# A change to a kernel

A Trainium2 kernel in raw Bass. Each change is traced through the code before it is run; then its result is given, and at the end why.

## The inputs

From the reference program:

~~~python
D_MODEL = 1024
BATCH = 1
SEQ = 512
DEPTH = 1
DEC_BATCH = 8
DEC_SEQ = 8
PAST_LEN = 1024
PAGE_SIZE = 128
POOL_WIDTH = D_MODEL // 2
POOL_WINDOWS = (2, 4, 8, 16)
POOL_GROUPS = len(POOL_WINDOWS)
POOL_GROUP_WIDTH = POOL_WIDTH // POOL_GROUPS
POOL_STATE = max(POOL_WINDOWS) - 1
HEAD_DIM = 64
N_HEADS = (D_MODEL - POOL_WIDTH) // HEAD_DIM
N_KV = 2
REP = N_HEADS // N_KV
NSA_WIDTH = N_HEADS * HEAD_DIM
KV_WIDTH = N_KV * HEAD_DIM
L_CMP = 32
STRIDE = 16
L_SEL = 64
TOP_N = 16
WINDOW = 512
N_BUCKETS = 32
MAX_DIST = 128
D_FF = ((8 * D_MODEL // 3 + 127) // 128) * 128
IN_WIDTH = POOL_WIDTH + NSA_WIDTH + 6 * KV_WIDTH + 3 * N_HEADS
ALPHA = (2.0 * DEPTH) ** 0.25
BETA = (8.0 * DEPTH) ** -0.25
Q_BLOCK = 64
LN_EPS = 1e-5
NEG = -1e30
kernel_name = "hymba_pool_nsa_macaron_decode_step"
~~~

The reference program's inputs, by name, type and shape:

~~~text
x_prompt: float32 [1, 512, 1024]
x_sample: float32 [8, 8, 1024]
c_prompt: float32 [1, 1024]
c_sample: float32 [8, 1024]
cache_k_cmp: float32 [1, 80, 128, 2, 64]
cache_v_cmp: float32 [1, 80, 128, 2, 64]
cache_k_slc: float32 [1, 80, 128, 2, 64]
cache_v_slc: float32 [1, 80, 128, 2, 64]
page_table: int32 [8, 8]
state_k_win: float32 [1, 8, 512, 2, 64]
state_v_win: float32 [1, 8, 512, 2, 64]
state_pool: float32 [1, 8, 15, 512]
w_ada: float32 [1, 1024, 9216]
b_ada: float32 [1, 9216]
ln_gain: float32 [1, 3, 1024]
ln_bias: float32 [1, 3, 1024]
w_ffn1_in: float32 [1, 1024, 5632]
w_ffn1_out: float32 [1, 2816, 1024]
w_ffn2_in: float32 [1, 1024, 5632]
w_ffn2_out: float32 [1, 2816, 1024]
w_in: float32 [1, 1024, 1816]
w_phi_k1: float32 [1, 2048, 64]
w_phi_k2: float32 [1, 64, 64]
w_phi_v1: float32 [1, 2048, 64]
w_phi_v2: float32 [1, 64, 64]
cmp_pos: float32 [1, 32, 64]
w_pool: float32 [1, 4, 128, 128]
pool_scale: float32 [1, 512]
w_out: float32 [1, 1024, 1024]
rel_bias: float32 [8, 32]
~~~

## The kernel

This version passes the check below. Parts that the changes do not touch are left out, as marked.

~~~python
from contextlib import ExitStack
import numpy as np
import concourse.bass as bass
from concourse import mybir
F32 = mybir.dt.float32
F32R = mybir.dt.float32r
I32 = mybir.dt.int32
ALU = mybir.AluOpType
ACT = mybir.ActivationFunctionType
AX = mybir.AxisListType
P = 128
D = 1024
KT = D // P
TP = 512
NB = 8
NI = 8
TS = NB * NI
T = TP + TS
HT = T // 2
NC = 1 + NB
FF = 2816
FT = FF // P
NH, NG, REP, DH = 8, 2, 4, 64
# ... lines 24 to 27 left out
CP = (TP - LC) // STR + 1
CS = (PAST - LC) // STR + 1
LSEL = 64
NBLK = PAST // LSEL + 1
# ... lines 32 to 44 left out
PHASES = [("setup", 0, 4, 4), ("ffn1_in", 2 * FT, FT, FT), ("ffn1_out", 3 * KT, 4, 4), ("ln0", 0, 1, 1),
          ("w_in", 15, 8, 7), ("w_out", 8, 4, 4), ("ln1", 0, 1, 1), ("ffn2_in", 2 * FT, FT, FT),
          ("ffn2_out", 3 * KT, 4, 4), ("ln2", 0, 1, 1), ("y", 0, 3, 2)]
CH0, SL0 = {}, {}
_c, _s = 0, [0, 0]
for _n, _k, _a, _b in PHASES:
    CH0[_n], SL0[_n] = _c, tuple(_s)
    _c, _s = _c + _k, [_s[0] + _a, _s[1] + _b]
NCHUNK = _c
PV_BADA, PV_G, PV_B, PV_PS = 0, 72, 96, 120
PV_N = 124
# ... lines 56 to 63 stand in the diff
    large = ex + (np.log(n / np.float32(ex)) / np.float32(np.log(MAXD / ex)) * np.float32(NBKT - ex)).astype(np.int32)
    b = np.concatenate([[0], np.where(n < ex, n.astype(np.int32), np.minimum(large, NBKT - 1))])
    return [int(np.argmax(b == k)) for k in range(NBKT)] + [len(b)]
def build(nc, x_prompt, x_sample, c_prompt, c_sample, cache_k_cmp, cache_v_cmp, cache_k_slc, cache_v_slc,
# ... lines 68 to 72 left out
    ds = bass.ds
    with ExitStack() as ctx:
        def sb(name, shape, dt=F32, where=ctx):
            return where.enter_context(nc.sbuf_tensor(name, shape, dt))
        def sem(name):
            return ctx.enter_context(nc.semaphore(name))
        XT = sb("XT", [P, KT, T])
        RAW = sb("RAW", [P, 2, WCH])
        WH = sb("WH", [P, 2, WCH], F32R)
        WL = sb("WL", [P, 2, WCH], F32R)
# ... lines 83 to 89 stand in the diff
        T2 = sb("T2", [P, 2, T])
        RSUM = sb("RSUM", [P, P])
        COV = sb("COV", [P, NBLK])
        JV = sb("JV", [P, NBLK - 3])
        RCN = sb("RCN", [P, PST])
        MU = sb("MU", [P, T])
        RS = sb("RS", [P, T])
        over = ExitStack()
        UH = sb("UH", [P, KT, T], F32R, over)
        UL = sb("UL", [P, KT, T], F32R, over)
        HH = sb("HH", [P, FT, T], F32R, over)
        HL = sb("HL", [P, FT, T], F32R, over)
        over.close()
        AR2N, AR1N = 2 * KT * T, 2 * FT * T
        AR2 = sb("AR2", [P, AR2N])
        AR1 = sb("AR1", [P, AR1N])
        def carve(ar, size, sizes):
# ... lines 107 to 110 left out
            assert at <= size, (at, size)
            return out
        v0 = carve(AR1, AR1N, [("XN", 5 * D), ("CN", D), ("CSL", D), ("PVN", P), ("TAB", NBKT), ("BT", BTW), ("BW", BWW)])
        XN = v0["XN"].rearrange("p (t n) -> p t n", t=5)
        CN, CSL, PVN, TAB, BT, BW = (v0[k] for k in ("CN", "CSL", "PVN", "TAB", "BT", "BW"))
        ps = ctx.enter_context(nc.psum_tensor("ps", [P, 8, 512], F32))
# ... lines 117 to 119 left out
        hi_done = sem("hi_done")
        split_done = sem("split_done")
        chunk_mm = sem("chunk_mm")
# ... lines 123 to 128 stand in the diff
        c_in = sem("c_in")
        vec_in = sem("vec_in")
        x_in = sem("x_in")
# ... lines 132 to 136 left out
        pv_t = sem("pv_t")
# ... lines 138 to 161 left out
        def tile_at(tensor, m):
            return tensor[:, ds(m, 1), :].rearrange("p a (h t) -> p (a h) t", h=2)
        def load_chunk(sp, n, slot, parts, inc_before):
            sp.wait_ge(split_done, n + 1)
            for dst, src in parts:
                sp.dma_start(dst, src).then_inc(raw_full[slot], 16)
# ... lines 168 to 170 left out
        for ph, k, _a2, _b2 in PHASES:
            if k:
                RF0[ph] = tuple(tot)
                for j in range(k):
                    tot[(CH0[ph] + j) % 2] += 16 * DMAS[ph]
        def landed(ph, slot, k):
            return RF0[ph][slot] + 16 * DMAS[ph] * (k + 1)
        def hi(act, n, slot, full):
            act.wait_ge(raw_full[slot], full)
            act.wait_ge(chunk_mm, n + 1)
            nc.scalar.activation(WH[:, slot, :], RAW[:, slot, :], ACT.Copy).then_inc(hi_done, 1)
# ... lines 182 to 202 left out
        def split_args(ph, j, it=None, per=0):
            n = CH0[ph] + j
            slot = n % 2
# ... lines 206 to 214 left out
        def mod_dve(m, i):
# ... lines 216 to 226 left out
            nc.vector.tensor_tensor(us, us, sh, ALU.add).then_inc(u32_ready, 1)
# ... lines 228 to 231 left out
        def mod_hi(act, m, i):
            act.wait_ge(u32_ready, KT * i + m + 1)
            nc.scalar.activation(UH[:, m, :], T2[:, m % 2, :], ACT.Copy).then_inc(uh_done, 1)
# ... lines 235 to 248 left out
        def ln_dve(dve, i, mod):
            dve.wait_ge(stat_mm, i + 1)
            nc.vector.tensor_scalar(tok2(MU[:, :]), psv(0), 1.0 / D, None, ALU.mult).then_inc(slot_free[0], 1)
# ... lines 252 to 255 left out
            nc.vector.tensor_scalar(tok2(RS[:, :]), psv(1), 1.0 / D, EPS, ALU.mult, ALU.add).then_inc(slot_free[1], 1)
            nc.vector.drain()
            dve.sem_inc(var_ready, 1)
# ... lines 259 to 261 left out
            for m in range(KT + 2):
                if m < KT:
                    nc.vector.tensor_tensor(XT[:, m, :], XT[:, m, :], RS[:, :], ALU.mult).then_inc(normed, 1)
# ... lines 265 to 269 left out
        def ln_act(act, i, mod):
            for m in range(KT):
                act.wait_ge(centered, KT * i + m + 1)
                act.wait_ge(sq_used, KT * i + m + 1)
                nc.scalar.activation(T2[:, m % 2, :], XT[:, m, :], ACT.Square).then_inc(sq_ready, 1)
            act.wait_ge(var_ready, i + 1)
            nc.scalar.activation(MU[:, :], RS[:, :], ACT.Sqrt).then_inc(sd_ready, 1)
            for m in range(KT + 1):
                if m < KT:
                    act.wait_ge(normed, KT * i + m + 1)
                    nc.scalar.activation(XT[:, m, :], XT[:, m, :], ACT.Identity,
                                         bias=PV[:, PV_B + 8 * i + m:PV_B + 8 * i + m + 1],
                                         scale=PV[:, PV_G + 8 * i + m:PV_G + 8 * i + m + 1]).then_inc(ln_out, 1)
                if mod is not None and m >= 1:
                    mod_hi(act, m - 1, mod)
        def residual(dve, m, s, gate, count):
            dve.wait_ge(chunk_mm, count)
            g = ADA[:, ds(m + GATE[gate], 1), :]
            buf = T2[:, 0, :]
            nc.vector.tensor_tensor(buf[:, 0:HT].unsqueeze(1), ps[:, 2 * s:2 * s + 1, 0:HT],
                                    g[:, :, 0:1].to_broadcast([P, 1, HT]), ALU.mult)
            nc.vector.tensor_tensor(buf[:, HT:TP].unsqueeze(1), ps[:, 2 * s + 1:2 * s + 2, 0:TP - HT],
                                    g[:, :, 0:1].to_broadcast([P, 1, TP - HT]), ALU.mult)
            nc.vector.tensor_tensor(buf[:, TP:T].rearrange("p (b t) -> p b t", b=NB),
                                    ps[:, 2 * s + 1, TP - HT:HT].rearrange("p (b t) -> p b t", b=NB),
                                    g[:, 0, 1:NC].unsqueeze(2).to_broadcast([P, NB, NI]),
                                    ALU.mult).then_inc(slot_free[s], 1)
            nc.vector.drain()
            nc.vector.scalar_tensor_tensor(out=XT[:, ds(m, 1), :], in0=XT[:, ds(m, 1), :], scalar=ALPHA,
                                           in1=buf.unsqueeze(1), op0=ALU.mult, op1=ALU.add)
            nc.vector.drain()
            nc.vector.tensor_tensor(RS[:, :].unsqueeze(1), RS[:, :].unsqueeze(1), XT[:, ds(m, 1), :], ALU.add)
        def ffn_pe(pe, i):
            a, b = f"ffn{i}_in", f"ffn{i}_out"
            pe.wait_ge(u_split, KT * (1 if i == 1 else 4))
# ... lines 305 to 328 stand in the diff
                for j in range(4):
                    in_act(act, i, a, it, j, split_args(a, j + 1, it, 4))
            for j in range(4):
# ... lines 332 to 346 stand in the diff
                nc.scalar.activation(tok2(MU[:, :]), psv(0), ACT.Silu).then_inc(slot_free[0], 1)
# ... lines 348 to 353 stand in the diff
            if j % 2 == 1:
                dve.wait_ge(slot_free[0], SL0[a][0] + 2 + it * 2 + j // 2)
                dve.wait_ge(chunk_mm, CH0[a] + it * 4 + (j + 3))
                dve.wait_ge(hl_done, FT * (i - 1) + 1 + f)
                nc.vector.tensor_tensor(tok2(T2[:, 0, :]), tok2(MU[:, :]), psv(1), ALU.mult).then_inc(slot_free[1], 1)
                dve.wait_ge(hh_done, FT * (i - 1) + 1 + f)
                nc.vector.tensor_tensor(HL[:, ds(f, 1), :], T2[:, 0, :].unsqueeze(1),
                                        HH[:, ds(f, 1), :].bitcast(F32), ALU.subtract).then_inc(hl_done, 1)
        def ffn_dve(dve, i):
            a, b = f"ffn{i}_in", f"ffn{i}_out"
            with dve.Fori(0, FT // 2 - 1) as it:
                for j in range(4):
                    n, s, _f = split_args(a, j + 1, it, 4)
                    in_dve(dve, i, a, it, j, (n, s))
            for j in range(4):
# ... lines 369 to 376 stand in the diff
                for s in range(2):
                    for c in range(3):
                        nx = nxts(3 * s + c)
                        if nx:
                            lo(dve, nx[0], nx[1])
                    residual(dve, it * 2 + s, s, 0 if i == 1 else 2, CH0[b] + it * 6 + (3 * s + 2 + 3))
                nc.vector.drain()
            with dve.Fori(0, KT // 2 - 1) as it:
                out_body(it, lambda j: split_args(b, j + 1, it, 6))
            out_body(KT // 2 - 1, lambda j: (lambda q: split_args(*q) if q else None)(
# ... lines 387 to 392 stand in the diff
            w2v = w2[0].rearrange("(k p) n -> p k n", p=P)
            def body(it):
                for j in range(4):
                    slot = (CH0[a] + j) % 2
                    col = (it * 2 + j // 2) * P + (j % 2) * FF
# ... lines 398 to 411 stand in the diff
                    k0, nk = sum(OUTK[:c]), OUTK[c]
# ... lines 413 to 441 stand in the diff
                               ("G", 4096), ("CB", 1024), ("PCX", 1024), ("ONAT", 2048)])
        QT = v1["QT"].rearrange("p (m t) -> p m t", m=15)
        NAT = v1["NAT"].rearrange("p (t n) -> p t n", t=5)
# ... lines 445 to 450 left out
        def win_parts(slot, c0, c1):
            wv = w_in[0].rearrange("(k p) n -> p k n", p=P)
            dst = RAW[:, slot, :].rearrange("p (k n) -> p k n", k=KT)
            return [(dst[:, :, 0:64], wv[:, :, c0]), (dst[:, :, 64:128], wv[:, :, c1])]
# ... lines 455 to 460 left out
        def attn_sp(sp):
            a = "w_in"
            n0 = CH0[a]
            with sp.Fori(0, 2) as it:
                for j in range(2):
                    c = (it * 2 + j) * P
                    load_chunk(sp, it * 2 + (n0 + j), (n0 + j) % 2, win_parts((n0 + j) % 2, ds(c, 64), ds(c + 64, 64)), None)
            with sp.Fori(0, 2) as it:
                for j in range(2):
                    c = (it * 2 + j) * 64 + 512
                    load_chunk(sp, it * 2 + (n0 + 4 + j), (n0 + j) % 2,
                               win_parts((n0 + j) % 2, ds(c, 64), ds(c + 256, 64)), None)
            with sp.Fori(0, 3) as it:
                for j in range(2):
                    c = (it * 2 + j) * P + 1024
                    load_chunk(sp, it * 2 + (n0 + 8 + j), (n0 + j) % 2, win_parts((n0 + j) % 2, ds(c, 64), ds(c + 64, 64)), None)
            wv = w_in[0].rearrange("(k p) n -> p k n", p=P)
            slot = n0 % 2
            dst = RAW[:, slot, :].rearrange("p (k n) -> p k n", k=KT)
            load_chunk(sp, n0 + 14, slot, [(dst[:, :, 12 * q:12 * q + 12], wv[:, :, 1792 + 12 * q:1804 + 12 * q])
                                           for q in range(2)], None)
            n0 = CH0["w_out"]
            wo = w_out[0]
            def out_load(q, j):
                slot = (n0 + j) % 2
                cols = ds((q + j) * P, P)
                dst = RAW[:, slot, :].rearrange("p (k n) -> p k n", k=KT)
                load_chunk(sp, q + (n0 + j), slot,
                           [(dst[:, 0:4, :], wo[0:512, cols].rearrange("(k p) n -> p k n", p=P))]
# ... lines 490 to 506 left out
            sp.wait_ge(ada_mm, 2 + 72)
# ... lines 508 to 529 left out
            with sp.Fori(0, 4) as it:
                sp.wait_ge(sk_t, it * 6 + 6)
                for b in range(2):
                    for j in range(NPG):
                        page = sp.value_load(IX[0:1, ds(it * 16 + (b * NPG + j), 1)], min_val=0, max_val=79)
                        sp.dma_start(KSN[:, b, j, :], cache_k_slc[0, ds(page, 1)].rearrange("a p g d -> (a p) (g d)")).then_inc(ksn_full, 16)
                    sp.dma_start(KWN[:, b], state_k_win[0, ds(it * 2 + b, 1)].rearrange("a (j p) g d -> p (a j) (g d)", p=P)).then_inc(kwn_full, 16)
                sp.wait_ge(o_t, 4)
                sp.wait_ge(sav_done, it + 1)
                for b in range(2):
                    sp.dma_start(VWN[:, b], state_v_win[0, ds(it * 2 + b, 1)].rearrange("a (j p) g d -> p (a j) (g d)", p=P)).then_inc(vwn_full, 16)
# ... lines 541 to 543 left out
        def attn_pool(pool):
# ... lines 545 to 607 left out
            with pool.Fori(0, 4) as it:
# ... lines 609 to 612 left out
                nc.gpsimd.tensor_copy(KTW[:, :, WIN:WIN + NI],
                                      QT[:, MKW, ds(it * 16 + TP, 16)].rearrange("p (b i) -> p b i", b=2)).then_inc(sq_copy, 1)
                pool.wait_ge(sav_done, it + 1)
                for b in range(2):
                    for j in range(NPG):
                        page = pool.value_load(IX[0:1, ds(it * 16 + (b * NPG + j), 1)], min_val=0, max_val=79)
                        pool.dma_start(VSN[:, b, j, :], cache_v_slc[0, ds(page, 1)].rearrange("a p g d -> (a p) (g d)")).then_inc(vsn_full, 16)
                nc.gpsimd.tensor_copy(VCSS[0:CS], VCN[0:CS, ds(it * 2, 2), :])
                nc.gpsimd.tensor_copy(VNWS[0:NI], VNW[0:NI, ds(it * 2, 2)]).then_inc(sv_copy, 1)
# ... lines 622 to 626 left out
        def attn_pe(pe):
# ... lines 628 to 649 left out
            nc.tensor.transpose(ps[:, 5, 0:LP], POSN[0:LP, :], IDN[0:LP, 0:LP]).then_inc(pos_t, 1)
# ... lines 651 to 686 left out
            for t in range(4):
                for h in range(NH):
                    g, r = h // REP, h % REP
                    o = r * P + g * DH
                    mm = nc.tensor.matmul(ps[:, 4 + t, o:o + DH], PTC[32 * t:32 * t + 32, h, :],
                                          VCP[32 * t:32 * t + 32, g * DH:(g + 1) * DH], start=True, stop=True,
                                          tile_position=(32 * t, 0))
# ... lines 694 to 747 left out
            with pe.Fori(0, 4) as it:
# ... lines 749 to 766 left out
                nc.tensor.transpose(ps[:, 6, 0:P], SX[:, XC0:XC0 + P], IDN[:, :]).then_inc(sct, 1)
# ... lines 768 to 814 left out
                nc.tensor.transpose(ps[:, 6, 256:384], OW[:, :], IDN[:, :]).then_inc(so_t, 1)
# ... lines 816 to 821 left out
        def attn_act(act):
            a = "w_in"
            def evac(m, s, scale, n):
                act.wait_ge(chunk_mm, n + 3)
                dst = QT[:, ds(m, 1), :].rearrange("p a (h t) -> p (a h) t", h=2)
                nc.scalar.activation(dst, psv(s), ACT.Copy, scale=scale).then_inc(slot_free[s], 1)
            for m0, its, scale in ((0, 2, 1.0), (4, 2, QSC), (8, 3, 1.0)):
                with act.Fori(0, its) as it:
                    for j in range(2):
                        n, slot, full = split_args(a, m0 + j + 1, it, 2)
# ... lines 832 to 834 left out
            act.wait_ge(chunk_mm, CH0[a] + 14 + 3)
            nc.scalar.activation(tok2(QT[0:24, MG, :]), ps[0:24, 0:2, 0:HT], ACT.Sigmoid).then_inc(slot_free[0], 1)
            act.drain()
            act.sem_inc(win_done, 15)
            for k, (t, tiles, dst) in enumerate(NATG):
                if k % 2 == 0:
                    n = P if t < 4 else TS
                    act.wait_ge(nat_t, k + 1)
                    nc.scalar.activation(dst[0:n], ps[0:n, k % 4, 0:len(tiles) * P], ACT.Copy).then_inc(nat_a, 1)
            act.wait_ge(ix_in, 16)
            act.wait_ge(gn_t, 1)
            nc.scalar.activation(GN.rearrange("p c h t -> p (c h) t"),
                                 ps[:, 4, 0:P].rearrange("p (t n) -> p n t", t=4)[:, 0:24, :], ACT.Copy).then_inc(gn_ready, 1)
            act.wait_ge(spn_t, 1)
            nc.scalar.activation(EXS.rearrange("p g b t -> p (g b t)"), ps[:, 6, 0:480], ACT.Copy).then_inc(exs_ready, 1)
# ... lines 850 to 858 left out
            nc.scalar.activation(G[:, 0:4, :], GS[:, :, ::-1], ACT.Copy).then_inc(rev_done, 1)
# ... lines 860 to 871 left out
            nc.scalar.activation(WBI[:, :], AWF[:, 1032:1032 + WIN + NI][:, ::-1], ACT.Copy).then_inc(rev_done, 1)
            act.wait_ge(cpt, 1)
            nc.scalar.activation(PTC[:, 0:4, :].rearrange("p h n -> p (h n)"), ps[:, 2, :], ACT.Copy).then_inc(cpt_a, 1)
            with act.Fori(0, REP) as it:
                for i in range(16):
# ... lines 877 to 881 left out
                    if i % 2 == 1:
# ... lines 883 to 886 left out
                        nc.scalar.activation(PT[:, 0, 0:nk], ps[:, 4, 0:nk], ACT.Copy).then_inc(pt_a, 1)
            for r in range(2):
                act.wait_ge(o_t, r + 1)
                nc.scalar.activation(QT[:, 4 + r, 0:TP], ps[:, r, :], ACT.Copy).then_inc(o_a, 1)
            for g in range(4):
                act.wait_ge(pm_mm, g + 1)
                b = 4 + 2 * (g % 2)
                nc.scalar.activation(tok2(QT[:, g, :]), ps[:, b:b + 2, 0:HT], ACT.Copy,
                                     scale=PV[:, PV_PS + g:PV_PS + g + 1]).then_inc(pm_done, 1)
            with act.Fori(0, 4) as it:
                def keys(k):
                    act.wait_ge(sk_t, it * 6 + (k + 7))
                    dst = KTS[:, k // 2, 0:512] if k < 4 else KTW[:, 0, 0:512]
                    nc.scalar.activation(dst, ps[:, 4, :], ACT.Copy).then_inc(sk_a, 1)
# ... lines 901 to 909 left out
                nc.scalar.activation(SPC[0:CS, :], ps[0:CS, 6, 0:P], ACT.Copy).then_inc(spc_ev, 1)
# ... lines 911 to 914 left out
                nc.scalar.activation(SPT[:, 0:512], ps[:, 4, :], ACT.Copy).then_inc(sp_a, 1)
# ... lines 916 to 919 left out
                nc.scalar.activation(SPT[:, 1024:1536], ps[:, 4, :], ACT.Copy).then_inc(sp_a, 1)
# ... lines 921 to 930 left out
            for m in range(KT):
                nc.scalar.activation(UH[:, m, :], QT[:, m, :], ACT.Copy).then_inc(uh_done, 1)
            for j in range(8):
                hi(act, *split_args(*next_chunk("w_out", j)))
        def attn_dve(dve):
            a = "w_in"
            for j in range(15):
                n, slot, _f = split_args(*next_chunk(a, j))
                lo(dve, n, slot)
            for k, (t, tiles, dst) in enumerate(NATG):
                if k % 2 == 1:
                    n = P if t < 4 else TS
                    dve.wait_ge(nat_t, k + 1)
                    nc.vector.tensor_copy(dst[0:n], ps[0:n, k % 4, 0:len(tiles) * P]).then_inc(nat_d, 1)
# ... lines 945 to 975 left out
            nc.vector.scalar_tensor_tensor(out=v1["PCX"][:, :], in0=v1["CB"][:, :], scalar=BIG / 10, in1=v1["PCX"][:, :],
                                           op0=ALU.is_lt, op1=ALU.mult).then_inc(cp_ready, 1)
# ... lines 978 to 983 left out
            for t in range(4):
                dve.wait_ge(ocm, t + 1)
                nc.vector.tensor_tensor(ONAT[:, t, :].rearrange("p (r g n) -> p r g n", r=REP, g=NG),
                                        ps[:, 4 + t, :].rearrange("p (r g n) -> p r g n", r=REP, g=NG),
                                        WC[:, :, t].rearrange("p (g r) -> p r g", g=NG).unsqueeze(3).to_broadcast([P, REP, NG, DH]),
                                        ALU.mult).then_inc(on_init, 1)
            nc.vector.drain()
            with dve.Fori(0, REP) as it:
                dve.wait_ge(s_mm, it * 16 + 1)
                nc.vector.tensor_copy(QS.unsqueeze(1), QT[:, ds(it + 4, 1), 0:TP]).then_inc(qs_ready, 1)
# ... lines 994 to 1007 left out
                def combine(g):
# ... lines 1009 to 1014 left out
                    nc.vector.tensor_tensor(TMPO, ps[:, 6 + g, :].rearrange("p (c t n) -> p c t n", c=2, t=4),
                                            WGT[:, g].unsqueeze(3).to_broadcast([P, 2, 4, DH]), ALU.mult).then_inc(comb[g], 1)
# ... lines 1017 to 1029 left out
            dve.sem_inc(on_done, 1)
# ... lines 1031 to 1040 left out
            with dve.Fori(0, 4) as it:
                def keys(k):
                    dve.wait_ge(sk_t, it * 6 + (k + 7))
                    dst = KTS[:, k // 2, 512:1024] if k < 4 else KTW[:, 1, 0:512]
                    nc.vector.tensor_copy(dst, ps[:, 5, :]).then_inc(sk_d, 1)
# ... lines 1046 to 1057 left out
                nc.vector.scalar_tensor_tensor(out=cx, in0=cx, scalar=TINY, in1=cx, op0=ALU.is_ge, op1=ALU.mult).then_inc(spc_n, 1)
# ... lines 1059 to 1104 left out
                nc.vector.tensor_tensor(OW[:, 0:DH], OW[:, 0:DH], SO[:, 2], ALU.add).then_inc(ow_ready, 1)
# ... lines 1106 to 1111 left out
            for j in range(8):
                n, slot, _f = split_args(*next_chunk("w_out", j))
# ... lines 1114 to 1116 left out
            dve.sem_inc(sum_ready, 1)
# ... lines 1118 to 1121 left out
        PM = v2["PM"].rearrange("p (v g l n) -> p v g l n", v=2, g=NG, l=LP)
# ... lines 1123 to 1131 left out
        KTS = v3["KTS"].rearrange("p (b t) -> p b t", b=2)
        KTW = v3["KTW"].rearrange("p (b t) -> p b t", b=2)
# ... lines 1134 to 1230 left out
        def page_load(eng, pool_in, kv, b, first, j):
            page = eng.value_load(IX[0:1, ds((first + b) * NPG + j, 1)], min_val=0, max_val=79)
            eng.dma_start(PG[64 * (j % 2):64 * (j % 2) + 64, b, j // 2, :],
                          pool_in[0, ds(page, 1)].rearrange("a (t q) g d -> (a t) (q g d)", q=2)).then_inc(pg_full[b], 16)
# ... lines 1235 to 1269 left out
        def prompt_blocks(eng, kv):
            for g in range(NG):
                for q in range(2):
                    src = QT[64 * g:64 * g + 64, MKC + kv, :]
                    src = bass.AP(src.tensor, src.offset + q, [list(src.ap[0]), [2, LP], [STR, CP]])
                    dst = PM[64 * q:64 * q + 64, kv, g, :, 0:CP]
                    if kv:
                        nc.scalar.activation(dst, src, ACT.Copy)
                    else:
                        nc.vector.tensor_copy(dst, src)
            for g in range(NG):
                if kv:
                    nc.scalar.activation(PM[:, kv, g, :, CP], ps[:, 5, 0:LP], ACT.Copy).then_inc(pm_ready, 1)
                else:
                    nc.vector.tensor_copy(PM[:, kv, g, :, CP], ps[:, 5, 0:LP]).then_inc(pm_ready, 1)
        def compress_evac(eng, kv, q):
            for half in range(2):
                for b in range(4):
                    n = 8 * kv + 4 * half + b
# ... lines 1289 to 1291 left out
                    for g in range(NG):
                        dst = KT8[64 * q:64 * q + 64, g, 4 * half + b, :]
                        src = ps[64 * g:64 * g + 64, 2 * (b % 2) + q, :]
                        if q == 0:
                            ev = nc.scalar.activation(dst, src, ACT.Copy)
                        else:
                            ev = nc.vector.tensor_copy(dst, src)
# ... lines 1299 to 1302 left out
        def compress_gelu(act, kv):
            act.wait_ge(pconv, kv + 1)
            act.wait_ge(conv_done, kv + 1)
            nc.scalar.activation(BV[:, kv:kv + 1], ps[:, 6 + kv, CP:CP + 1], ACT.Copy)
# ... lines 1307 to 1314 left out
        def _(sp):
            sp.dma_start(CN[0:1, :], c_prompt).then_inc(c_in, 16)
            sp.dma_start(CN[1:NC, :], c_sample).then_inc(c_in, 16)
            for at, src in ((PV_BADA, b_ada[0].rearrange("(t p) -> t p", p=P)),
# ... lines 1319 to 1321 left out
                sp.dma_start(PVN[at:at + src.shape[0], :], src).then_inc(vec_in, 16)
            for t in range(4):
                sp.dma_start(XN[:, t, :], x_prompt[0, t * P:(t + 1) * P, :]).then_inc(x_in, 16)
# ... lines 1325 to 1333 stand in the diff
            YN = AR1[:, 0:2 * D].rearrange("p (s n) -> p s n", s=2)
            for t in range(5):
                sp.wait_ge(y_a, t + 1)
                sp.wait_ge(y_d, t + 1)
                dst = y_p[0, t * P:(t + 1) * P, :] if t < 4 else y_s.rearrange("b t n -> (b t) n")
                sp.dma_start(dst, YN[0:P if t < 4 else TS, t % 2, :]).then_inc(y_out[t % 2], 16)
            sp.wait_ge(y_out[0], 48)
            sp.wait_ge(y_out[1], 32)
            final_waits(sp)
# ... lines 1343 to 1352 stand in the diff
                nc.gpsimd.affine_select(out=RSUM[:, :], in_=RSUM[:, :], compare_op=ALU.not_equal, fill=1.0, base=-NI * r,
                                        pattern=[[-32, 4], [0, REP], [-1, NI]], channel_multiplier=1)
            nc.gpsimd.memset(COV[:, :], 1.0)
            pool.drain()
            nc.gpsimd.affine_select(out=COV[:, :], in_=COV[:, :], compare_op=ALU.is_ge, fill=0.0, base=1,
                                    pattern=[[-4, NBLK]], channel_multiplier=1)
            pool.drain()
            nc.gpsimd.affine_select(out=COV[:, :], in_=COV[:, :], compare_op=ALU.is_ge, fill=0.0, base=3,
                                    pattern=[[4, NBLK]], channel_multiplier=-1)
            for t in range(PST):
                nc.gpsimd.memset(RCN[:, t:t + 1], float(np.float32(1.0) / np.float32(t + 1)))
            nc.gpsimd.iota(JV[:, :], pattern=[[1, NBLK - 3]], base=1, channel_multiplier=0,
                           allow_small_or_imprecise_dtypes=True).then_inc(consts, 1)
# ... lines 1366 to 1369 left out
            nc.gpsimd.tensor_scalar(TAB[0:NH, :], TAB[0:NH, :], -1.0, 0.0, ALU.mult, ALU.add)
# ... lines 1371 to 1373 left out
            for dst, top in ((BT, BTW - EOFF), (BW, WIN)):
                nc.gpsimd.tensor_copy(dst[0:NH, EOFF:EOFF + ex], TAB[0:NH, 0:ex])
                for b in range(ex, NBKT):
                    lo_, hi_ = runs[b], min(runs[b + 1], top)
                    last = nc.gpsimd.tensor_copy(dst[0:NH, EOFF + lo_:EOFF + hi_],
# ... lines 1379 to 1381 left out
            pool.dma_start(BTD, BT[0:NH, :]).then_inc(bt_out, 16)
            pool.dma_start(BWD, BW[0:NH, :]).then_inc(bt_out, 16)
            attn_pool(pool)
# ... lines 1385 to 1402 stand in the diff
            act.wait_ge(bt_out, 32)
            ffn_act(act, 1)
            ln_act(act, 0, 1)
# ... lines 1406 to 1410 left out
            for t in range(5):
# ... lines 1412 to 1414 left out
                    act.wait_ge(y_out[s], 16 * (t // 2))
                nc.scalar.activation(YN[0:n, s, 0:512], ps[0:n, 2 * s, :], ACT.Copy).then_inc(y_a, 1)
        @block.tensor
# ... lines 1418 to 1423 stand in the diff
            pe.sem_inc(t_done, 4)
            pe.sem_inc(av_done, 2)
            pe.sem_inc(sk_t, 6)
            pe.sem_inc(ss_mm, 1)
            pe.sem_inc(sav_done, 1)
            pe.wait_ge(consts, 1)
            pe.wait_ge(c_silu, 1)
            for k in range(KT):
                mm = nc.tensor.transpose(ps[:, 6, k * NC:(k + 1) * NC], CSL[0:NC, k * P:(k + 1) * P], IDN[0:NC, 0:NC])
            mm.then_inc(c_t, 1)
            pe.wait_ge(vec_in, 64)
            nc.tensor.transpose(ps[:, 7, 0:PV_N], PVN[0:PV_N, :], IDN[0:PV_N, 0:PV_N]).then_inc(pv_t, 1)
            pe.wait_ge(x_in, 80)
            for f in range(KT):
                s = f % 2
                pe.wait_ge(slot_free[s], f // 2 + 1)
                for t in range(4):
                    nc.tensor.transpose(ps[:, 2 * s, t * P:(t + 1) * P], XN[:, t, f * P:(f + 1) * P], IDN[:, :])
# ... lines 1442 to 1450 stand in the diff
            ln_pe(pe, 1)
            ffn_pe(pe, 2)
            ln_pe(pe, 2)
# ... lines 1454 to 1456 left out
            for t in range(5):
# ... lines 1458 to 1461 left out
                for m in range(KT):
                    mm = nc.tensor.transpose(ps[0:n, 2 * s + m // 4, (m % 4) * P:(m % 4 + 1) * P],
                                             XT[:, m, t * P:t * P + n], IDN[:, :])
                mm.then_inc(y_t, 1)
        @block.vector
        def _(dve):
            dve.sem_inc(split_done, 2)
            dve.sem_inc(hl_done, 1)
            dve.sem_inc(kt_d, 2)
            dve.sem_inc(x_ready, 4)
            dve.sem_inc(comb[0], 1)
            dve.sem_inc(comb[1], 1)
            dve.sem_inc(sk_d, 1)
            dve.sem_inc(sx_slc, 1)
            dve.sem_inc(so_comb, 1)
            dve.sem_inc(slot_free[0], 1)
            dve.sem_inc(slot_free[1], 1)
# ... lines 1479 to 1486 stand in the diff
            dve.wait_ge(slot_free[1], 5)
            for m in range(KT + 1):
                if m < KT:
# ... lines 1490 to 1531 left out
~~~

## The check

Each version is built for the chip and then run in the instruction-level simulator with its race detector on. The run must end, and the outputs must be finite and agree with the reference within bounds. A version can fail by a data race, a semaphore race, a deadlock, NaN or inf, wrong values, a read of memory that it has not written, or a refusal by the build. The simulator fills memory that was never written with NaN and refuses most reads of bytes that still belong to an earlier tile.

## Change 1, to the kernel above

~~~diff
--- before.py
+++ after.py
@@ -56,8 +56,8 @@
 SHIFT = (0, 24, 48)
 SCALE = (8, 32, 56)
 GATE = (16, 40, 64)
-ADA_PRE = 16
-ADA_REST = 72 - ADA_PRE
+ACOL = 256
+ADA_PRE, ADA_IN, ADA_OUT = 8, FT, 36 - 8 - FT
 def bucket_runs():
     n = np.arange(1, PAST + NI, dtype=np.float32)
     ex = NBKT // 2
@@ -83,7 +83,8 @@
         AW = sb("AW", [P, 2, WCH])
         ADA = sb("ADA", [P, 72, NC])
         PV = sb("PV", [P, PV_N])
-        CT = sb("CT", [P, KT, NC])
+        CT = sb("CT", [P, KT, 32])
+        SEL = sb("SEL", [P, NC])
         IDN = sb("IDN", [P, P])
         ONE = sb("ONE", [P, P])
         IX = sb("IX", [1, NB * NPG], I32)
@@ -123,6 +124,8 @@
         slot_free = [sem("slot_free0"), sem("slot_free1")]
         ada_full = [sem("ada_full0"), sem("ada_full1")]
         ada_mm = sem("ada_mm")
+        ada_s = sem("ada_s")
+        ada_sum = sem("ada_sum")
         hh_done = sem("hh_done")
         hl_done = sem("hl_done")
         consts = sem("consts")
@@ -305,24 +308,34 @@
             with pe.Fori(0, FT // 2) as it:
                 for j in range(4):
                     s = j % 2
-                    assert (CH0[a] % 2) == 0 or i == 2
                     pe.wait_ge(slot_free[s], SL0[a][s] + 1 + it * 2 + j // 2)
                     product(pe, CH0[a] + it * 4 + j, (CH0[a] + j) % 2, s, 0, KT, UH, UL, True, True)
                     if i == 1:
-                        ada_pe(pe, 4, it * 4 + j, j % 2, ADA_PRE)
+                        n = it * 2 + (j // 2 + ADA_PRE)
+                        ada_part(pe, n, j // 2, j % 2)
+                        if j % 2 == 1:
+                            ada_add(pe, n - 1, 1 - j // 2, 4, it * (4 * NC) + (j // 2) * 2 * NC)
             if i == 1:
-                with pe.Fori(0, (ADA_REST - 2 * FT) // 2) as it:
-                    for j in range(2):
-                        ada_pe(pe, 4, it * 2 + (2 * FT + j), j, ADA_PRE)
+                ada_add(pe, ADA_PRE + ADA_IN - 1, 1, 4, 2 * ADA_IN * NC)
             pe.wait_ge(hl_done, FT * i + 1)
-            with pe.Fori(0, KT // 2) as it:
+            def out_body(it, ada):
                 for s in range(2):
                     pe.wait_ge(slot_free[s], SL0[b][s] + 1 + it)
                     k0 = 0
+                    n = it * 2 + (s + ADA_PRE + ADA_IN)
                     for c, nk in enumerate(OUTK):
                         j = 3 * s + c
                         product(pe, CH0[b] + it * 6 + j, (CH0[b] + j) % 2, s, k0, nk, HH, HL, c == 0, c == 2)
                         k0 += nk
+                        if ada and c < 2:
+                            ada_part(pe, n, s, c)
+                    if ada:
+                        ada_add(pe, n, s, 5, it * (4 * NC) + s * 2 * NC)
+            if i == 1:
+                with pe.Fori(0, ADA_OUT // 2) as it:
+                    out_body(it, True)
+            with pe.Fori(ADA_OUT // 2 if i == 1 else 0, KT // 2) as it:
+                out_body(it, False)
         def ffn_act(act, i):
             a, b = f"ffn{i}_in", f"ffn{i}_out"
             with act.Fori(0, FT // 2 - 1) as it:
@@ -332,15 +345,20 @@
                 q = 4 * (FT // 2 - 1) + j
                 ph, k = next_chunk(a, q)
                 in_act(act, i, a, FT // 2 - 1, j, split_args(ph, k))
+            assert ADA_OUT // 2 == KT // 2 - 1
             with act.Fori(0, KT // 2 - 1) as it:
                 for j in range(6):
                     hi(act, *split_args(b, j + 1, it, 6))
+                    if i == 1 and j % 3 == 1:
+                        ada_copy(act, it * 2 + (j // 3 + ADA_PRE + ADA_IN), j // 3, 1)
             for j in range(6):
                 nxt = next_chunk(b, 6 * (KT // 2 - 1) + j)
                 if nxt:
                     hi(act, *split_args(*nxt))
         def in_act(act, i, a, it, j, nxt):
             hi(act, *nxt)
+            if i == 1 and j == 2:
+                ada_copy(act, it * 2 + ADA_PRE, 0, 1)
             f = it * 2 + j // 2
             if j % 2 == 0:
                 act.wait_ge(chunk_mm, CH0[a] + it * 4 + (j + 3))
@@ -348,6 +366,8 @@
             else:
                 act.wait_ge(slot_free[1], SL0[a][1] + 2 + it * 2 + j // 2)
                 nc.scalar.activation(HH[:, ds(f, 1), :], T2[:, 0, :].unsqueeze(1), ACT.Copy).then_inc(hh_done, 1)
+            if i == 1 and j == 3:
+                ada_copy(act, it * 2 + (ADA_PRE + 1), 1, 1)
         def in_dve(dve, i, a, it, j, nxt):
             lo(dve, *nxt)
             f = it * 2 + j // 2
@@ -369,8 +389,7 @@
                 n, s, _f = split_args(*next_chunk(a, 4 * (FT // 2 - 1) + j))
                 in_dve(dve, i, a, FT // 2 - 1, j, (n, s))
             if i == 1:
-                dve.wait_ge(ada_mm, 2 + 72)
-                ada_evac_rest()
+                ada_evac_in(dve)
             nc.vector.memset(RS[:, :], 0.0)
             nc.vector.drain()
             def out_body(it, nxts):
@@ -387,6 +406,8 @@
                 next_chunk(b, 6 * (KT // 2 - 1) + j)))
             nc.vector.drain()
             dve.sem_inc(sum_ready, 1)
+            if i == 1:
+                ada_evac_out(dve)
         def ffn_sp(sp, i, w1, w2):
             a, b = f"ffn{i}_in", f"ffn{i}_out"
             w1v = w1[0].rearrange("(k p) n -> p k n", p=P)
@@ -398,14 +419,10 @@
                     load_chunk(sp, CH0[a] + it * 4 + j, slot,
                                [(RAW[:, slot, :].rearrange("p (k n) -> p k n", k=KT), w1v[:, :, ds(col, P)])], None)
                     if i == 1:
-                        ada_load(sp, it * 4 + (j + ADA_PRE), j % 2)
+                        ada_load(sp, it * 2 + (j // 2 + ADA_PRE), j % 2)
             with sp.Fori(0, FT // 2) as it:
                 body(it)
-            if i == 1:
-                with sp.Fori(0, (ADA_REST - 2 * FT) // 2) as it:
-                    for j in range(2):
-                        ada_load(sp, it * 2 + (2 * FT + j + ADA_PRE), j)
-            with sp.Fori(0, KT // 2) as it:
+            def out_body(it, ada):
                 for j in range(6):
                     slot = (CH0[b] + j) % 2
                     c = j % 3
@@ -413,29 +430,53 @@
                     load_chunk(sp, CH0[b] + it * 6 + j, slot,
                                [(RAW[:, slot, 0:nk * P].rearrange("p (k n) -> p k n", k=nk),
                                  w2v[:, k0:k0 + nk, ds((it * 2 + j // 3) * P, P)])], None)
+                    if ada and j % 3 < 2:
+                        ada_load(sp, it * 2 + (j // 3 + ADA_PRE + ADA_IN), j % 3)
+            if i == 1:
+                with sp.Fori(0, ADA_OUT // 2) as it:
+                    out_body(it, True)
+            with sp.Fori(ADA_OUT // 2 if i == 1 else 0, KT // 2) as it:
+                out_body(it, False)
         wav = w_ada[0].rearrange("(k p) n -> p k n", p=P)
-        def ada_load(sp, q, slot):
-            sp.wait_ge(ada_mm, q + 1)
-            sp.dma_start(AW[:, slot, :].rearrange("p (k n) -> p k n", k=KT),
-                         wav[:, :, ds(q * P, P)]).then_inc(ada_full[slot], 16)
-        def ada_pe(pe, bank, t, slot, before):
-            half = (before // 2)
-            pe.wait_ge(ada_full[slot], 16 * (half + 1) + 8 * (t - slot))
-            for k in range(KT):
-                mm = nc.tensor.matmul(ps[:, bank, ds(t * NC, NC)], AW[:, slot, k * P:(k + 1) * P], CT[:, k, :],
-                                      start=(k == 0), stop=(k == KT - 1))
+        def ada_load(sp, n, half):
+            sp.wait_ge(ada_mm, n * 2 + (half + 1))
+            sp.dma_start(AW[:, half, :].rearrange("p (k n) -> p k n", k=4),
+                         wav[:, 4 * half:4 * half + 4, ds(n * ACOL, ACOL)]).then_inc(ada_full[half], 16)
+        def ada_part(pe, n, odd, half):
+            if half == 0:
+                pe.wait_ge(ada_s, n + 1)
+            pe.wait_ge(ada_full[half], n * 16 + 16)
+            for k in range(4):
+                mm = nc.tensor.matmul(ps[32 * k:32 * k + 32, 6 + odd, 0:ACOL], CT[:, 4 * half + k, :],
+                                      AW[:, half, k * ACOL:(k + 1) * ACOL], start=(half == 0), stop=(half == 1),
+                                      tile_position=(0, 32 * k))
             mm.then_inc(ada_mm, 1)
-        def ada_evac(dst, bank, n):
+        def ada_add(pe, n, odd, bank, col):
+            pe.wait_ge(ada_s, n + 3)
+            for c in range(2):
+                mm = nc.tensor.matmul(ps[:, bank, ds(col + c * NC, NC)], T2[:, 1, odd * ACOL + c * P:odd * ACOL + (c + 1) * P],
+                                      SEL[:, :], start=True, stop=True)
+            mm.then_inc(ada_sum, 1)
+        def ada_copy(act, n, odd, late):
+            act.wait_ge(ada_mm, n * 2 + 4)
+            act.wait_ge(ada_sum, n + 1 + late)
+            nc.scalar.activation(T2[:, 1, odd * ACOL:(odd + 1) * ACOL], ps[:, 6 + odd, 0:ACOL], ACT.Copy).then_inc(ada_s, 1)
+        def ada_evac(dst, bank, c0, n):
             nc.vector.tensor_tensor(ADA[:, dst:dst + n, :],
-                                    ps[:, bank, 0:n * NC].rearrange("p (t c) -> p t c", c=NC),
+                                    ps[:, bank, c0:c0 + n * NC].rearrange("p (t c) -> p t c", c=NC),
                                     PV[:, dst:dst + n].unsqueeze(2).to_broadcast([P, n, NC]), ALU.add)
             nc.vector.drain()
-        def ada_evac_rest():
-            ada_evac(ADA_PRE, 4, ADA_REST)
-            for q in (1, 2):
-                nc.vector.tensor_scalar(ADA[:, SCALE[q]:SCALE[q] + 8, :], ADA[:, SCALE[q]:SCALE[q] + 8, :], 1.0, None, ALU.add)
-            for q in (0, 2):
-                nc.vector.tensor_scalar(ADA[:, GATE[q]:GATE[q] + 8, :], ADA[:, GATE[q]:GATE[q] + 8, :], 0.5, None, ALU.mult)
+        def ada_evac_in(dve):
+            dve.wait_ge(ada_sum, 2 + ADA_PRE + 1 + ADA_IN)
+            ada_evac(2 * ADA_PRE, 4, 2 * NC, 2 * ADA_IN)
+            nc.vector.tensor_scalar(ADA[:, SCALE[1]:SCALE[1] + 8, :], ADA[:, SCALE[1]:SCALE[1] + 8, :], 1.0, None, ALU.add)
+            nc.vector.tensor_scalar(ADA[:, GATE[0]:GATE[0] + 8, :], ADA[:, GATE[0]:GATE[0] + 8, :], 0.5, None, ALU.mult)
+            nc.vector.drain()
+        def ada_evac_out(dve):
+            dve.wait_ge(ada_sum, 2 + ADA_PRE + 1 + ADA_IN + ADA_OUT)
+            ada_evac(2 * (ADA_PRE + ADA_IN), 5, 0, 2 * ADA_OUT)
+            nc.vector.tensor_scalar(ADA[:, SCALE[2]:SCALE[2] + 8, :], ADA[:, SCALE[2]:SCALE[2] + 8, :], 1.0, None, ALU.add)
+            nc.vector.tensor_scalar(ADA[:, GATE[2]:GATE[2] + 8, :], ADA[:, GATE[2]:GATE[2] + 8, :], 0.5, None, ALU.mult)
             nc.vector.drain()
         v1 = carve(AR1, AR1N, [("QT", 15 * T), ("NAT", 5 * 768), ("VCN", NB * P), ("KCS", 512), ("KCP", 32), ("VCP", P),
                                ("GN", 96), ("GR", 16), ("QB", 512), ("WPL", 512), ("PX", 1584),
@@ -1325,9 +1366,9 @@
             sp.dma_start(XN[0:TS, 4, :], x_sample.rearrange("b t n -> (b t) n")).then_inc(x_in, 16)
             sp.dma_start(TAB[0:NH, :], rel_bias).then_inc(tab_in, 16)
             sp.dma_start(IX[:, :], page_table.rearrange("(a b) n -> a (b n)", a=1)).then_inc(ix_in, 16)
-            with sp.Fori(0, ADA_PRE // 2) as it:
+            with sp.Fori(0, ADA_PRE) as it:
                 for j in range(2):
-                    ada_load(sp, it * 2 + j, j)
+                    ada_load(sp, it, j)
             ffn_sp(sp, 1, w_ffn1_in, w_ffn1_out)
             attn_sp(sp)
             ffn_sp(sp, 2, w_ffn2_in, w_ffn2_out)
@@ -1343,10 +1384,16 @@
         @block.gpsimd
         def _(pool):
             nc.gpsimd.memset(IDN[:, :], 0.0)
+            nc.gpsimd.memset(CT[:, :, :], 0.0)
+            nc.gpsimd.memset(SEL[:, :], 0.0)
             nc.gpsimd.memset(ONE[:, :], 1.0)
             pool.drain()
             nc.gpsimd.affine_select(out=IDN[:, :], in_=IDN[:, :], compare_op=ALU.not_equal, fill=1.0, base=0,
                                     pattern=[[-1, P]], channel_multiplier=1).then_inc(consts, 1)
+            for k in range(4):
+                pool.drain()
+                nc.gpsimd.affine_select(out=SEL[:, :], in_=SEL[:, :], compare_op=ALU.not_equal, fill=1.0, base=-32 * k,
+                                        pattern=[[-1, NC]], channel_multiplier=1)
             nc.gpsimd.memset(RSUM[:, :], 0.0)
             for r in range(REP):
                 pool.drain()
@@ -1385,18 +1432,23 @@
         @block.scalar
         def _(act):
             act.sem_inc(kt_a, 2)
+            act.sem_inc(ada_s, 2)
             act.sem_inc(sk_a, 1)
             act.sem_inc(so_a, 1)
             act.wait_ge(c_in, 32)
             nc.scalar.activation(CSL[0:NC, :], CN[0:NC, :], ACT.Silu).then_inc(c_silu, 1)
             act.wait_ge(c_t, 1)
-            nc.scalar.activation(CT[:, :, :], ps[:, 6, 0:KT * NC].rearrange("p (k c) -> p k c", c=NC),
+            act.wait_ge(consts, 1)
+            nc.scalar.activation(CT[:, :, 0:NC], ps[:, 6, 0:KT * NC].rearrange("p (k c) -> p k c", c=NC),
                                  ACT.Copy).then_inc(ct_ready, 1)
             for f in range(KT):
                 s = f % 2
                 act.wait_ge(x_t, f + 1)
                 nc.scalar.activation(XT[:, f, 0:TP], ps[:, 2 * s, :], ACT.Copy)
                 nc.scalar.activation(XT[:, f, TP:T], ps[:, 2 * s + 1, 0:TS], ACT.Copy).then_inc(slot_free[s], 1)
+            with act.Fori(0, ADA_PRE // 2) as it:
+                for n in range(2):
+                    ada_copy(act, it * 2 + n, n, 0)
             for m in range(KT):
                 mod_hi(act, m, 0)
             hi(act, *split_args("ffn1_in", 0))
@@ -1418,6 +1470,7 @@
         def _(pe):
             pe.sem_inc(chunk_mm, 2)
             pe.sem_inc(ada_mm, 2)
+            pe.sem_inc(ada_sum, 2)
             pe.sem_inc(sq_used, 2)
             pe.sem_inc(kt_t, 4)
             pe.sem_inc(s_mm, 1)
@@ -1442,9 +1495,13 @@
                 nc.tensor.transpose(ps[:, 2 * s + 1, 0:TS], XN[0:TS, 4, f * P:(f + 1) * P],
                                     IDN[0:TS, 0:TS]).then_inc(x_t, 1)
             pe.wait_ge(ct_ready, 1)
+            pe.wait_ge(consts, 2)
             with pe.Fori(0, ADA_PRE // 2) as it:
-                for j in range(2):
-                    ada_pe(pe, 5, it * 2 + j, j, 0)
+                for n in range(2):
+                    for j in range(2):
+                        ada_part(pe, it * 2 + n, n, j)
+                for n in range(2):
+                    ada_add(pe, it * 2 + n, n, 5, it * (4 * NC) + n * 2 * NC)
             ffn_pe(pe, 1)
             ln_pe(pe, 0)
             attn_pe(pe)
@@ -1479,8 +1536,8 @@
             dve.wait_ge(pv_t, 1)
             nc.vector.tensor_copy(PV[:, :], ps[:, 7, 0:PV_N])
             nc.vector.drain()
-            dve.wait_ge(ada_mm, 2 + ADA_PRE)
-            ada_evac(0, 5, ADA_PRE)
+            dve.wait_ge(ada_sum, 2 + ADA_PRE)
+            ada_evac(0, 5, 0, 2 * ADA_PRE)
             nc.vector.tensor_scalar(ADA[:, 8:16, :], ADA[:, 8:16, :], 1.0, None, ALU.add)
             nc.vector.drain()
             dve.wait_ge(slot_free[0], 5)
~~~

### Trace

1. Hunks in order.
- Constants: ACOL=256; ADA_PRE=8, ADA_IN=FT=22, ADA_OUT=36-8-22=6. The unit n is now a 256-column group, 36 in all.
- Tensors: CT grows from [P,8,9] to [P,8,32]; SEL [P,9] is new (about 770 B per partition more).
- Semaphores `ada_s` and `ada_sum` are new.
- `ffn_pe`: `ada_part` into banks 6 and 7, `ada_add` into bank 4 (in-phase) and bank 5 (out-phase).
- `ffn_act`/`in_act`: `ada_copy` from banks 6/7 to T2[:,1,0:512].
- `ffn_dve`: `ada_evac_in` before the out phase, `ada_evac_out` after it.
- `ffn_sp`: loads of AW halves, two per n.
- Helpers rewritten; prologue changes on sync, gpsimd, scalar, tensor and vector.

2. AW load shape. WCH holds KT*P = 1024 columns, since `RAW[:, slot, :]` is viewed with k=KT and n=P. `AW[:, half, :]` with k=4 gives n=256=ACOL. The source is `wav[:, 4*half:4*half+4, ds(n*ACOL, ACOL)]`; the last n=35 ends at 9216=72*128. Shapes match.

3. Load against matmul counts. `ada_mm` starts at 2. Half h of group n waits `ada_mm >= 2n+h+1`, that is 2n+h-1 real parts done. The previous user of AW half h is part 2(n-1)+h, whose completion makes the count 2+2n-2+h+1 = 2n+h+1. Equal. `ada_full[h]` rises 16 per n; `ada_part` waits 16n+16. The next load on that semaphore is issued only after the previous part was consumed, so two DMAs never share it in flight. Closed.

4. Matmul legality. `ada_part`: lhsT is CT[:,4*half+k,:] (K=128, M=32), rhs is 256 columns, output is partitions 32k..32k+31, `tile_position=(0, 32 * k)`. The Trainium skill's tensor page takes the column tile from the output's start partition at 0/32/64/96, and these agree. Both operands are float32, 256 columns is 1 KiB, within one bank. Different column tiles may access one bank at once per the PSUM page.

5. Accumulation. Start on half 0 for each k clears bits of the bank in quadrant k only, as the zero region is bank × written quadrants. Half 1 of the same k adds CT[:,4+k]. So quadrant k holds the sum of k-chunks k and k+4; rows 32k+c, c<9, carry condition c, rows 9..31 carry zero from CT's memset. Summing four quadrants gives the full contraction. Between half 0 and half 1 of group n, does another start hit that bank? The bank is 6+odd, and in the loops only group n uses it between the two. Closed here.

6. `ada_add`: lhsT is T2[:,1,odd*256+c*128...] (K=128 rows, M=128 columns), rhs SEL [128,9], output [128,9] at col + c*9. SEL[32k+c, c] must be 1. `affine_select` value = -32k + p - c; not_equal keeps, equal fills 1. Four passes with `pool.drain()` before each. Result: output row is column within the 128-tile, column is condition. That is ADA[p, 2n+c, cond]. Correct. Start per 9-column output clears bits in bank 4/5 but not data, and nothing accumulates. Closed.

7. SEL readiness. PE waits `consts >= 2`; the second increment is on JV's iota, after the SEL selects on the same queue. The last SEL select is followed by `pool.drain()` inside the RSUM loop. Is `consts` reaching 2 exactly after both? The printed increments are on IDN and on JV, and the iota follows both. CT's memset precedes the first `pool.drain()`, then the IDN select increments `consts`; ACT waits `consts >= 1` before writing CT[:,:,0:NC]. PE waits `ct_ready`, covering all CT. Closed.

8. PE's prologue waits. Initial `ada_s`=2, `ada_sum`=2. Prologue trip it=0: part(0): `ada_s>=1` met; part(1): `ada_s>=2` met; add(0): `ada_s>=3`, needing copy 0. Copy 0 waits `ada_mm>=4` (both parts of group 0) and `ada_sum>=1`. Copy 1: `ada_mm>=6`, `ada_sum>=2`. Then add(0) makes `ada_sum` 3, add(1) 4. Trip 1: part(2) waits `ada_s>=3`: copy 0 done, bank 6 free. Copy 2 waits `ada_sum>=3`: add(0) done, T2 half 0 free. Last trip: groups 6,7; `ada_sum` ends 10 = 2+8, which the vector wait `2 + ADA_PRE` meets.

9. Does the load side of the prologue stall? Sync issues 16 loads, each gated by `ada_mm`; PE advances with ACT. ACT runs its XT evacuation loop first; PE's transposes precede. No cycle.

10. Banks 6 and 7 against earlier uses. Bank 6 held the CT transposes, read by ACT before `ct_ready`, which PE waits. Bank 7 held PV, transposed at `pv_t` and read by DVE: `nc.vector.tensor_copy(PV[:, :], ps[:, 7, 0:PV_N])`. The new `ada_part(pe, 1, 1, 0)` writes ps[:,7,0:256] in the first trip. What orders it after DVE's copy of PV? PE's waits from `pv_t` onward are `x_in>=80`, `slot_free[s] >= f//2+1`, `ct_ready`, `consts>=2`, `ada_s`, `ada_full`. `slot_free` at this point comes from initial DVE `sem_inc`s and from ACT's XT copies. The initial increments `dve.sem_inc(slot_free[0], 1)` stand before `dve.wait_ge(pv_t, 1)` in DVE's program, so they do not cover the copy. `ct_ready` comes from ACT, whose waits are `c_in`, `c_t`, `consts`. `ada_s` for group 1 is `>=2`, met by the initial `act.sem_inc(ada_s, 2)`. `ada_full[0]` for group 1 needs a sync load gated on `ada_mm`, itself PE's.

11. Could the lines between (1479 region, 1442 region) order it? The last hunk prints DVE's `dve.wait_ge(pv_t, 1)`, the copy with no increment, then `nc.vector.drain()`, then `dve.wait_ge(ada_sum, ...)`. Nothing between the copy and that wait increments anything. The kernel above, with hunk 1442, prints PE's transposes to `ct_ready` in full. ACT's stretch is printed too: from c_in through XT copies, no wait on DVE. Sync's earlier waits are loads only. So no chain leads from the PV copy to the first bank 7 write.

12. What did the old version do? It wrote bank 5 in the prologue and left bank 7 alone; PE's first later use of banks 6/7 came after DVE's evacuation. The XT transposes use banks 2*s and 2*s+1 with s<2, that is banks 0 to 3. So the change introduces a write in bank 7 columns 0..255, while PV's read covers columns 0..123, all quadrants. The reading engine is VectorE, the writer TensorE: the same bank and bytes, unordered.

13. Timing does not order it: after `pv_t` PE does eight rounds of transposes gated by ACT and a DMA, so the copy will normally have finished. The race detector judges ordering rather than elapsed time; a detector that saw only overlap could miss it. Does a hidden semaphore path exist through Pool? PE's `consts>=2` is incremented by gpsimd, whose printed path before JV has no waits on DVE. No path.

14. In-phase for i=1. Trip it: j=0,1 parts of n=8+2it (bank 6), j=2,3 parts of n+1 (bank 7). At j=1 add(n-1, odd 1), at column it*36; at j=3 add(n, odd 0), column it*36+18. Trip 0 j=1: n-1=7 is re-added, giving `ada_sum` one extra, columns 0..17 of bank 4, which the evacuation skips with c0=2*NC. It waits `ada_s>=10`: 2+8, met. Copy with late=1: n=8 needs `ada_sum>=10`, and T2 half 0's previous reader add(6) is done at 9. For n=9: `ada_sum>=11`, the repeated add(7); right. After the loop, the add of n=29 sits at column 44*9=396..413; total 414<=512. Count: 2+8+1+22=33, as `ada_evac_in` waits. Consistent.

15. T2[:,1,0:512] in-phase: `in_dve` uses T2[:,0]; mod_hi reads T2[:,m%2] before. Copies of the prologue precede `mod_dve` by DVE's wait on `ada_sum>=10`. Copy 8 follows `mod_hi`, whose reads of T2[:,1] happen earlier: it waits `ada_mm`, which PE raises after its `u_split` wait, and that follows DVE's wait on `uh_done`. Out-phase: `residual` uses T2[:,0]. `ada_evac_out` uses bank 5, 12*9=108 columns, count 39. `ada_evac_in` covers tiles 16..59, which includes GATE[0], SCALE[1], GATE[1], SHIFT[2] and SCALE[2]'s first four; SCALE[2] is adjusted later. Consistent.

16. Weighing: the arithmetic, counts and layouts hold; the single fault is the bank 7 write in the first prologue trip against DVE's PV read. It exists on every schedule as a missing edge. The forecast is a data race on `ps[:, 7]`. The remaining doubt is the eight unprinted lines near the prologue's edges, which the diff shows nearly whole.

Verdict before the run: it fails with a data race (chance of passing: 22 in 100).

### Result

The version failed with a data race.

~~~text
PsumBankConflict: PSUM bank conflict (core 0): PE WRITE(ps) and the earlier DVE READ(ps) both use PSUM bank 7, partitions 0-31, and nothing orders them: the earlier instruction is DVE instruction #1 and engine PE is only synchronized with DVE instructions through #0.
Prior Instruction I-7111 : DVE TensorCopy wait:S[pv_t]>=1 out=[dt.float32@PV_set:[[124, 128], [1, 124]]] in=[dt.float32@ps_set+3584:[[4096, 128], [1, 124]]] 
Current Instruction I-4351 :  PE Matmult wait:S[ada_full0]>=R[PE_tmp_4348] out=[dt.float32@ps_set+3584:[[4096, 32], [1, 256]]] in=[dt.float32@AW_set:[[2048, 128], [1, 256]], dt.float32@CT_set:[[256, 128], [1, 32]]] start_tensor_calc=True stop_tensor_calc=False tile_size=(128, 32) tile_position=(0, 0) 
~~~

## Trying a fix

Step 10 found this fault. The message's DVE TensorCopy, 124 columns read at `ps_set+3584`, is the PV copy; the PE Matmult writing 256 columns there is the bank 7 `ada_part`. A repair that keeps both uses in bank 7 must order the copy before it; handing over the DVE's `slot_free[1]` credit on completion of the copy needs no new semaphore.

~~~diff
--- before.py
+++ after.py
@@ -1533,7 +1533,6 @@
             dve.sem_inc(so_comb, 1)
             dve.sem_inc(slot_free[0], 1)
-            dve.sem_inc(slot_free[1], 1)
             dve.wait_ge(pv_t, 1)
-            nc.vector.tensor_copy(PV[:, :], ps[:, 7, 0:PV_N])
+            nc.vector.tensor_copy(PV[:, :], ps[:, 7, 0:PV_N]).then_inc(slot_free[1], 1)
             nc.vector.drain()
             dve.wait_ge(ada_sum, 2 + ADA_PRE)
~~~

PE waits for `slot_free[1]` at least 1 before the transposes of f=1. ACT can add its first increment only after those transposes, so the wait now proves the PV copy finished, before any `ada_part`. The PV transpose precedes that wait on PE, so no cycle forms, and the total of 5 stays. The remaining risk is a second fault in the new handshakes or in the reuse of banks 4 to 7 and `T2`; their printed counts agree, so a pass is more likely. Chance of passing: 79 in 100.

The patched version passed the check.

The run confirms that the patched version orders the `PV` copy before the first bank 7 write and ends without another fault; it was not run on a chip. The patch cures the fault, since PE cannot pass the `slot_free[1]` wait of f=1 until the copy completes. It gives up only the freedom of the f=1 transposes, and of PE's work after them, to overlap that copy. The prologue's use of bank 7 stays.

## Why change 1 failed

The message states the rule: two engines that use one PSUM bank on the same partitions need something that orders them. In the passing kernel the prologue's `ada_pe` wrote bank 5, away from the `PV` read, so no such order was needed there.

By the Trainium skill's PSUM page, hardware does not arbitrate: a TensorE write meeting a VectorE read raises `PSUM_COLLISION`. A run of the failing version on a chip could end with that error or wrong `PV` values if DVE ran late; this was not run.

The trace in hindsight. Step 10 decided it, by testing every PE wait between `pv_t` and the bank 7 write; steps 11 and 13 excluded paths through ACT, sync and Pool. The result names exactly that pair.

Step 16 is false in "the eight unprinted lines near the prologue's edges": the deciding PE, DVE and ACT stretches, and Pool's up to the iota, are printed in full. Sync's left-out lines there supply no order, as the message confirms.

Step 13's doubt about a detector that sees only overlap is settled: the message objects that "nothing orders them". The counts in steps 3, 8, 14 and 15 recompute correctly. Step 15 does not follow DVE's own reads of T2 in left-out lines; the patched version, with the same `ada_copy` calls, shows no fault there.

To carry over. When a change sends matmuls to a PSUM bank that TensorE did not write at that point before, find each other engine's last read or write of that bank on the same partitions. Check that a semaphore increment that proves that access complete reaches TensorE, directly or through other engines, before the first new write.
